# A change to a kernel

A Trainium2 kernel in raw Bass. Each change is traced through the code before it is run; then its result is given, and at the end why.

## The inputs

From the reference program:

~~~python
D_MODEL = 1024
BATCH = 1
SEQ = 512
DEPTH = 1
DEC_BATCH = 8
DEC_SEQ = 8
PAST_LEN = 4096
PAGE_SIZE = 128
PLE_DIM = 256
MIX_WIDTH = D_MODEL
MLSTM_WIDTH = MIX_WIDTH // 2
MLSTM_HEADS = 4
MLSTM_DH = MLSTM_WIDTH // MLSTM_HEADS
MLSTM_CHUNK = 64
POOL_WIDTH = MIX_WIDTH - MLSTM_WIDTH
POOL_WINDOWS = (2, 4, 8, 16)
POOL_GROUPS = len(POOL_WINDOWS)
POOL_GDIM = POOL_WIDTH // POOL_GROUPS
POOL_BUF = max(POOL_WINDOWS) - 1
IN_COLS = 4 * MLSTM_WIDTH + 2 * MLSTM_HEADS + POOL_WIDTH
N_EXPERTS = 64
TOP_K = 8
N_EXPERT_GROUPS = 8
TOPK_GROUPS = 4
EXPERT_FF = 256
SHARED_FF = 256
ROUTED_SCALE = 2.5
MOE_BLOCK = 1024
NORM_EPS = 1e-6
kernel_name = "hymba_mlstm_pool_moe_ple_step"
~~~

The reference program's inputs, by name, type and shape:

~~~text
x_prompt: float32 [1, 512, 1024]
x_sample: float32 [8, 8, 1024]
p_prompt: float32 [1, 1, 512, 256]
p_sample: float32 [1, 8, 8, 256]
state_C: float32 [1, 8, 4, 128, 128]
state_n: float32 [1, 8, 4, 128]
state_m: float32 [1, 8, 4]
state_pool: float32 [1, 8, 15, 512]
norm_mix_g: float32 [1, 1024]
w_in: float32 [1, 1024, 2568]
b_igate: float32 [1, 4]
b_fgate: float32 [1, 4]
head_norm_g: float32 [1, 512]
w_pool: float32 [1, 4, 128, 128]
pool_scale: float32 [1, 512]
w_out: float32 [1, 1024, 1024]
norm_ffn_g: float32 [1, 1024]
router_w: float32 [1, 1024, 64]
router_bias: float32 [1, 64]
ex_w1: float32 [1, 64, 1024, 256]
ex_w3: float32 [1, 64, 1024, 256]
ex_w2: float32 [1, 64, 256, 1024]
sh_w1: float32 [1, 1024, 256]
sh_w3: float32 [1, 1024, 256]
sh_w2: float32 [1, 256, 1024]
norm_ple_g: float32 [1, 1024]
w_ple_gate: float32 [1, 1024, 1024]
w_ple_proj: float32 [1, 256, 1024]
final_norm_g: float32 [1024]
~~~

## The kernel

This version passes the check below. Parts that the changes do not touch are left out, as marked.

~~~python
from contextlib import ExitStack
import concourse.bass as bass
from concourse import mybir
F32 = mybir.dt.float32
I32 = mybir.dt.int32
BF16 = mybir.dt.bfloat16
ALU = mybir.AluOpType
ACT = mybir.ActivationFunctionType
AX = mybir.AxisListType
P = 128
EPS = 1e-6
NEG = -1e30
# ... lines 13 to 77 left out
    return [NT - 1] + list(range(NT - 1))
def expert_steps(kinds):
    steps, p = [], 0
    for kind in kinds:
        if kind == "S":
            steps.append(("S", (p,), 0))
            p += 1
        elif kind == "Q":
            steps.append(("Q", (p, p + 1), 0))
            p += 2
        else:
            steps += [("P", (p, p + 1), 0), ("P", (p + 2, p + 1), 1), ("P", (p + 3, p + 1), 2)]
            p += 4
    return steps
def decoder_step(nc, x_prompt, x_sample, p_prompt, p_sample, state_C, state_n, state_m, state_pool,
                 norm_mix_g, w_in, b_igate, b_fgate, head_norm_g, w_pool, pool_scale, w_out,
                 norm_ffn_g, router_w, router_bias, ex_w1, ex_w3, ex_w2, sh_w1, sh_w3, sh_w2,
                 norm_ple_g, w_ple_gate, w_ple_proj, final_norm_g,
                 y_prompt, y_sample, C_prompt, n_prompt, m_prompt, pool_prompt,
                 C_sample, n_sample, m_sample, pool_sample):
    _, SEQ, DM = x_prompt.shape
    NB, DS, _ = x_sample.shape
    H = state_C.shape[2]
    NE = ex_w1.shape[1]
    FF = ex_w1.shape[3]
    PLE = p_prompt.shape[3]
    R = state_pool.shape[2]
    NP_ = SEQ // P
    NT = NP_ + 1
    NS = NB * DS
    T = SEQ + NS
    TH = T // 2
    TAIL = tail_order(NT)
    KT = DM // P
    MW = H * P
    DE = P + 1
    ROWS = [P] * NP_ + [NS]
    SEGP = R + SEQ
    SEGS = R + DS
    EXT = SEGP + NB * SEGS
    NG = 8
    K = 8
# ... lines 120 to 132 stand in the diff
        for p in places:
            ENDS[p] = n
    REFILL = {n: [] for n in range(HS)}
    holds = {HOMES[p]: p for p in range(5)}
    for p in range(5, HP + 5):
        was = holds[HOMES[p % HP]]
        REFILL[ENDS[was]].append(p)
        holds[HOMES[p % HP]] = p if p < HP else p - HP
    assert sorted(ENDS) == list(range(HP)) and sum(map(len, REFILL.values())) == HP
    LANES = {"S": 4, "P": 3, "Q": 2}
    SHARED_ORDER = [0, 1, NP_, 2, 3]
    NY = 2 * NP_ + 1
    SECOND = {10: (0, 1, 2), 21: (3,), 22: (4, 5), 33: (6, 7, 8)}
    assert [n for j in sorted(SECOND) for n in SECOND[j]] == list(range(NY))
    TE = NE + 7
    assert (SEQ, NS, DM, H, NE, FF, PLE, R) == (512, 64, 1024, 4, 64, 256, 256, 15)
    STORES = 1 + 1 + NB + 2 + 1 + NB + 2
    BLK = [0]
    for j in range(NP_):
        BLK.append(BLK[-1] + SEQ - P * j)
    ctx = ExitStack()
    with ctx:
        def sb(name, shape, dt=F32):
            return ctx.enter_context(nc.sbuf_tensor(name, shape, dt))
        def sem(name):
            return ctx.enter_context(nc.semaphore(name))
        def tok(i):
            return slice(P * i, P * i + ROWS[i])
        xs_dram = nc.dram_tensor("xs_dram", [T, DM], F32).ap()
        m_dram = nc.dram_tensor("m_dram", [H, SEQ], F32).ap()
        xs_quarter = xs_dram.rearrange("t (q n) -> (t q) n", q=4)
        y_dram = nc.dram_tensor("y_dram", [K * T + 2, DM], F32).ap()
        x = sb("x", [P, NT, DM])
        xT = sb("xT", [P, KT, T])
        mixpj = sb("mixpj", [P, NT * DM])
        mixT = mixpj[:, 0:KT * T].rearrange("p (c t) -> p c t", t=T)
        proj = mixpj[:, :].rearrange("p (i n) -> p i n", n=DM)
        ring = sb("ring", [P, 2, KT * 512])
        g_a = sb("g_a", [P, DM])
        wide = sb("wide", [P, 2 * DM])
        junk, g_b = wide[:, 0:DM], wide[:, DM:2 * DM]
        m_bc = [g_b[:, SEQ * b:SEQ * b + SEQ] for b in range(2)]
        ident = sb("ident", [P, P])
        tri = sb("tri", [P, P])
        before = sb("before", [P, P], BF16)
# ... lines 178 to 212 left out
        def ex(n):
            return carve("experts", n)[0]
# ... lines 215 to 276 left out
        rcnt = mx(H * 16).rearrange("p (g n) -> p g n", n=16)
        rcnt_i = mx(H * 16).bitcast(I32).rearrange("p (g n) -> p g n", n=16)
        kw = over(d_at, 2 * MW).rearrange("p (b j d) -> p b j d", j=NP_, d=P)
        kws = over(c_at, 2 * P).rearrange("p (h d) -> p h d", d=P)
        wp_raw, wp_at = carve("mixer", H * P)
        wp = wp_raw.rearrange("p (g d) -> p g d", d=P)
        Ds = over(wp_at, H * NS).rearrange("p (h t) -> p h t", t=NS)[0:NS]
        PTs = over(wp_at + H * NS, H * NS).rearrange("p (h t) -> p h t", t=NS)[0:NS]
        Cp = over(q_at + 2 * MW, H * DE).rearrange("p (h e) -> p h e", e=DE)
        n0nat = over(c_at + MW + H * NS, P)[0:NB * H, :]
        nout = over(c_at + MW + H * NS + P, 2 * P)[0:NB * H, :]
        pp_raw, pp_at = carve("mixer", 2 * MW)
        ppo = pp_raw[0:R, 0:MW]
        pso = pp_raw[0:NS, MW:2 * MW]
        low = [pp_raw[:, TH * m:TH * m + TH] for m in range(2)]
        fac = mx(6 * NT * H).rearrange("p (k i h) -> p k i h", i=NT, h=H)
        ha = over(q_at, 2 * MW).rearrange("p (b n) -> p b n", n=MW)
        WORDS = 2 * KT * FF
        homes = [ex(WORDS + 2 * DM) for _ in range(2)]
        xT_flat = xT[:, :, :].rearrange("p c t -> p (c t)")
        w13 = [ring[:, 0, :]] + [t[:, 0:WORDS] for t in homes] + [xT_flat[:, 0:WORDS], mixpj[:, 0:WORDS]]
        w13 = [t.rearrange("p (w c f) -> p w c f", w=2, f=FF) for t in w13]
        w2s = [ring[:, 1, 0:2 * DM], ring[:, 1, 2 * DM:4 * DM]] + [t[:, WORDS:] for t in homes] + [wide[:, :]]
        w2s = [t.rearrange("p (c n) -> p c n", n=DM) for t in w2s]
        NC = 5 * NT
        xgT_raw, xgT_at = carve("experts", 2 * DM)
        xgT = [xgT_raw[:, DM * k:DM * k + DM].rearrange("p (c t) -> p c t", t=P) for k in range(2)]
        np_w = ex(NE)[0:1, :]
        ex(2 * K * DM - TE * NC - used["experts"])
        table = ex(TE * NC).rearrange("p (e c) -> p e c", c=NC)
        tmod = table[:, :, 0:NT]
        tquo = table[:, :, NT:2 * NT]
        tpick = table[:, :, 2 * NT:NC].bitcast(BF16).rearrange("p e (i c) -> p e i c", c=6)
        xg = [ex(DM) for _ in range(2)]
        lower = ex(NG * NG).rearrange("p (a b) -> p a b", b=NG)
        top = ex(NT * K).rearrange("p (i k) -> p i k", k=K)
        ids, key_col, rank_col = (ex(1)[0:NE, :] for _ in range(3))
        revs = ex(NE)[0:NE, :]
        sh_at = anat_at - 2 * KT * FF
        assert used["experts"] <= sh_at and sh_at >= nb_at + H * DE
        og = [arena[:, sh_at + DM * k:sh_at + DM * k + DM] for k in range(2)]
        sw13 = arena[:, sh_at:anat_at].rearrange("p (w c f) -> p w c f", w=2, f=FF)
        ex(anat_at - used["experts"])
        hs = ex(FF)
        hh = ex(FF)
        hu = ex(FF)
        hT = ex(2 * P).rearrange("p (c t) -> p c t", t=P)
        cols = [ex(NC) for _ in range(2)]
        match32 = [ex(NT * P // 2).bitcast(BF16).rearrange("p (i q j) -> p i q j", q=4, j=32) for _ in range(2)]
        inq = [ex(NT * 4).rearrange("p (i a) -> p i a", a=4) for _ in range(2)]
        valq = [ex(NT * 4 * 6 // 2).bitcast(BF16).rearrange("p (i a c) -> p i a c", a=4, c=6) for _ in range(2)]
        picked = ex(4 * 6).rearrange("p (a c) -> p a c", c=6)
        colsx = ex(NC)
        matchx_raw = ex(NT * P // 2)
        matchx = matchx_raw.bitcast(BF16).rearrange("p (i q j) -> p i q j", q=4, j=32)
        rank_row, keys = (ex(NE)[0:NE, :] for _ in range(2))
        hits_raw = ex(NE)
        hits = hits_raw[0:NE, :]
        inqx = hits_raw[:, 0:NT * 3].rearrange("p (i a) -> p i a", a=3)
        valqx = hits_raw[:, NT * 3:NT * 3 + NT * 3 * 6 // 2].bitcast(BF16).rearrange("p (i a c) -> p i a c", a=3, c=6)
        np_k, np_c = keys[0:1, :].bitcast(I32), rank_row[0:1, :]
        rank_i, rev_i = (matchx_raw[0:NE, NE * k:NE * k + NE].bitcast(I32) for k in range(2))
        id_i = matchx_raw[0:NE, 2 * NE:2 * NE + 1].bitcast(I32)
        selb = ex(NT * NE // 2).bitcast(BF16).rearrange("p (i e) -> p i e", e=NE)
        sc_, bi_, t1_ = (g_a[:, NT * NE * k:NT * NE * (k + 1)].rearrange("p (i e) -> p i e", e=NE) for k in range(3))
        place_i, quo_i, mod_i = (t.bitcast(I32) for t in (sc_, bi_, t1_))
        rbias = g_a[:, 3 * NT * NE:3 * NT * NE + NE]
        sw2 = arena[:, sh_at + 2 * DM:sh_at + 4 * DM].rearrange("p (c n) -> p c n", n=DM)
        ptile = [xg[1][:, PLE * i:PLE * i + PLE] for i in range(NP_)] + [xgT_raw[:, 0:PLE]]
        sel_at = DM // 2
        t2_, sel_, gt_ = (xgT_raw[:, sel_at + NT * NE * k:sel_at + NT * NE * (k + 1)].rearrange("p (i e) -> p i e", e=NE)
                          for k in range(3))
        gs_ = xgT_raw[:, sel_at + 3 * NT * NE:sel_at + 3 * NT * NE + 8 * NT * NG].rearrange(
            "p (k i g) -> p k i g", i=NT, g=NG)
        assert sel_at + 3 * NT * NE + 8 * NT * NG <= 2 * DM and KT * (T + NE) <= NT * DM
        assert xgT_at + sel_at >= v_at and xgT_at + 2 * DM <= nb_at and NP_ * PLE <= DM and PLE <= sel_at
        hTs = [mixpj[:, WORDS + 2 * P * i:WORDS + 2 * P * (i + 1)] for i in range(3)] + [
            xT_flat[:, WORDS:WORDS + 2 * P], mixpj[:, WORDS + 6 * P:WORDS + 6 * P + 2 * NS]]
        hTs = [t.rearrange("p (c t) -> p c t", c=2) for t in hTs]
        rw = mixpj[:, KT * T:KT * T + KT * NE].rearrange("p (c e) -> p c e", e=NE)
        QS = NB * (NS + DS)
        qws = [xT_flat[:, QS * h:QS * h + QS] for h in range(H)]
        qwd = xT_flat[:, 0:H * QS].rearrange("p (h b s) -> p h b s", h=H, s=NS + DS)[:, :, :, 0:DS]
        w_pj = arena[:, sh_at + 2 * DM:sh_at + 4 * DM].rearrange("p (c h n) -> p c h n", c=2, h=2)
        pTp = g_a[:, 0:2 * SEQ].rearrange("p (c t) -> p c t", t=SEQ)
        pTs = pTs_raw[:, :].rearrange("p (c t) -> p c t", t=NS)
        def pT(i):
            return pTp[:, :, P * i:P * i + P] if i < NP_ else pTs
        place32 = [c[:, 0:NT] for c in cols]
        placeq = [c[:, NT:2 * NT] for c in cols]
        pick6 = [c[:, 2 * NT:NC].bitcast(BF16).rearrange("p (i c) -> p i c", i=NT) for c in cols]
        xs2 = [over(k_at + DM * b, DM) for b in range(2)]
        gsig = xg
        y8 = [arena[:, b * K * DM:(b + 1) * K * DM].rearrange("p (k n) -> p k n", n=DM) for b in range(2)]
        partf = sb("partf", [P, NT])
        tilef = sb("tilef", [P, NT])
        toki = sb("toki", [P, 2 * NT], I32)
        token = [sb(f"token{k}", [P, 4]) for k in range(2)]
        rowf = [sb(f"rowf{k}", [P, 1]) for k in range(2)]
        slot = [sb(f"slot{k}", [P, 4], I32) for k in range(DEPTH)]
        yrow = [sb(f"yrow{k}", [P, 1], I32) for k in range(DEPTH)]
        outrow = [sb(f"outrow{k}", [P, 1], I32) for k in range(2)]
        gate = [sb(f"gate{k}", [P, 1]) for k in range(DEPTH)]
        np_f = sb("np_f", [1, 4])
        np_i = sb("np_i", [1, 2], I32)
        bank = [ctx.enter_context(nc.psum_tensor(f"bank{k}", [P, 512], F32)) for k in range(8)]
# ... lines 383 to 393 left out
        filled = sem("filled")
# ... lines 395 to 422 left out
        (s_cols, s_inq, s_onehot, s_index, s_picked, s_gate, s_h, s_xgT, s_out1, s_silu, s_hT, s_out0,
         s_psel, s_mm1, s_pht, s_mm2) = (sem(n) for n in (
             "s_cols", "s_inq", "s_onehot", "s_index", "s_picked", "s_gate", "s_h", "s_xgT", "s_out1", "s_silu",
             "s_hT", "s_out0", "s_psel", "s_mm1", "s_pht", "s_mm2"))
# ... lines 427 to 442 left out
        def free_bank(pe, *key):
# ... lines 444 to 447 left out
            return bank[seat(g)]
        def full_bank(eng, *key):
            eng.wait_ge(filled, AT[key] + 1)
            return bank[seat(AT[key])]
# ... lines 452 to 477 left out
        def kind(j):
            return HALF[j % HS][0]
        def shares(j):
            return kind(j) != "S"
        def places(j):
            return [HP * (j // HS) + p for p in HALF[j % HS][1]]
        def turn_of(j):
            return HALF[j % HS][2]
        def joins(j):
            return kind(j) == "Q" or (kind(j) == "P" and turn_of(j) == 0)
        def depth(j):
            return j % STEPS % DEPTH
        def home(p):
            return HOMES[p % HP]
        def loads_before(p):
            q = p % HP
            return p // HP * LOADS[home(p)] + HOMES[0:q].count(home(p))
        Y_BANKS = (0, 1, 3)
        SHARED = [0]
        for j in range(2 * STEPS):
            SHARED.append(SHARED[-1] + joins(j))
# ... lines 499 to 502 left out
        def _(sp):
# ... lines 504 to 578 left out
            def load_shared(dst, w):
                for b in range(4):
                    sp.dma_start(dst[32 * b:32 * b + 32].rearrange("k (m a) f -> k m (a f)", a=2),
                                 by_quarters(w[0])[b]).then_inc(s_sh, 16)
            sp.wait_ge(s_stat, 16 * (1 + 1 + NB + 2))
            after(sp, "Ms", 1)
            load_shared(sw13[:, 1], sh_w3)
            def keep_xs(i):
                sp.wait_ge(s_xs, i + 1)
                sp.dma_start(xs_dram[P * i:P * i + ROWS[i], :], xs2[i % 2][0:ROWS[i], :]).then_inc(s_xsd[i % 2], 16)
            wait_drained(sp, "Cp", 3)
            sp.dma_start(C_prompt[0, 0].rearrange("h d e -> d h e"), Cp[:, :, 0:P]).then_inc(s_stat, 16)
            sp.wait_ge(s_ha, NP_)
            load_shared(sw13[:, 0], sh_w1)
            keep_xs(0)
            keep_xs(1)
            keep_xs(2)
            wait_drained(sp, "C", 3, 2)
            for b in range(NB):
                sp.dma_start(C_sample[0, b].rearrange("h d e -> d h e"), C0[:, b, :, 0:P]).then_inc(s_stat, 16)
            keep_xs(3)
            def load13(k, e):
                for w, src in enumerate((ex_w1, ex_w3)):
                    sp.dma_start(w13[k][:, w],
                                 src[0, bass.ds(e, 1)].rearrange("a (p c) f -> p (a c) f", c=KT)).then_inc(s_w13[k], 16)
            def load2(k, e):
                sp.dma_start(w2s[k], ex_w2[0, bass.ds(e, 1)].rearrange("a (p c) n -> p (a c) n", c=2)
                             ).then_inc(s_w2[k], 16)
            def expert(m):
                return sp.value_load(order[0:1, bass.ds(m, 1)], min_val=0, max_val=NE - 1)
            after(sp, "wo", NP_, 0)
            load13(home(0), NE - 1)
            load2(home(0), NE - 1)
            wait_drained(sp, "nout")
            sp.dma_start(n_sample[0].rearrange("b h d -> (b h) d"), nout[:, 0:P]).then_inc(s_stat, 16)
            sp.dma_start(n_prompt[0, 0], nout[0:H, P:2 * P]).then_inc(s_stat, 16)
            keep_xs(4)
            sp.wait_ge(s_ha, NT)
            for i in range(NP_):
                sp.dma_start(ptile[i], p_prompt[0, 0, P * i:P * i + P, :]).then_inc(s_p, 16)
            sp.dma_start(ptile[NP_][0:NS, :], p_sample[0].rearrange("b t n -> (b t) n")).then_inc(s_p, 16)
            sp.wait_ge(s_stat, 16 * STORES)
# ... lines 621 to 627 stand in the diff
                load2(home(p), NE - 1 - p)
            sp.dma_start(sw2, sh_w2[0].rearrange("(c p) n -> p c n", p=P)).then_inc(s_sh2, 16)
            sp.wait_ge(s_order, 2)
            sp.wait_ge(s_np, 1)
            passes = sp.value_load(np_i[0:1, 0:1], min_val=1, max_val=PASSES)
            def half_pass(done, place, stop):
                e = {}
                for n in range(HS + 1):
                    now = [p for p in REFILL[n] if p < stop] if n < HS else []
                    then = [p for p in REFILL[n - 1] if p < stop] if n else []
                    for p in now:
                        e[p] = expert(place(p))
                    if now:
                        sp.wait_ge(s_mm1, done + (n + 1))
                    for p in now:
                        load13(HOMES[p % HP], e[p])
                    if then:
                        sp.wait_ge(s_mm2, done + n)
                    for p in then:
                        load2(HOMES[p % HP], e[p])
            with sp.Fori(0, passes * 2 - 1) as h:
                half_pass(h * HS, lambda p: sp.snap((h * HP + p) % NE), HP + 5)
            more = sp.value_load(np_i[0:1, 1:2], min_val=0, max_val=PASSES - 1)
            half_pass(more * STEPS + HS, lambda p: HP + p, HP)
            sp.wait_ge(s_mm1, more * STEPS + (max(SECOND) + 1))
            for n in range(2):
                sp.dma_start(w_pj[:, :, n], w_ple_proj[0, :, 512 * n:512 * n + 512].rearrange("(c p) n -> p c n", p=P)
                             ).then_inc(s_pj, 16)
            final = {HOMES[p]: ENDS[p] + HS for p in range(HP)}
            sp.wait_ge(s_mm1, more * STEPS + (final[0] + 1))
            load_chunk("gt1")
            sp.wait_ge(s_mm2, more * STEPS + (max(final[0], final[1]) + 1))
            load_chunk("gt0")
            sp.wait_ge(s_mm2, more * STEPS + STEPS)
            sp.dma_start(g_b[:, :], bc(final_norm_g)).then_inc(s_gb, 16)
            for b in range(2):
                sp.wait_ge(s_scatter[b], passes * (STEPS // 2 * 16) + 16)
            yk = y_dram[0:K * T, :].rearrange("(t k) n -> t k n", k=K)
            ysample = y_dram[K * SEQ:K * T, :].rearrange("(p k) n -> p k n", k=4)
            for n in range(2):
                sp.dma_start(y8[0][:, 2 * n:2 * n + 2], ysample[:, 2 * n:2 * n + 2]).then_inc(s_ys[n], 16)
            for a, i in enumerate(TAIL):
# ... lines 670 to 687 left out
        def _(pool):
# ... lines 689 to 857 left out
            for what, ps, _ in HALF:
# ... lines 859 to 864 left out
            RANKS = {"S": FIXED - 1, "P": 4, "Q": NE - HP // 16 * 6}
# ... lines 866 to 868 left out
            for what, ps, n in HALF:
# ... lines 870 to 877 left out
            pool.iota(rank_i[:, 0:FIXED], pattern=[[1, FIXED]], base=0, channel_multiplier=0)
            pool.iota(id_i, pattern=[[0, 1]], base=0, channel_multiplier=1)
            pool.iota(rev_i[:, 0:NE - FIXED], pattern=[[-1, NE - FIXED]], base=NE - 1, channel_multiplier=0)
            link(pool.iota(rev_i[:, NE - FIXED:NE], pattern=[[1, FIXED]], base=1, channel_multiplier=0))
# ... lines 882 to 884 left out
            pool.tensor_scalar(revs[:, NE - FIXED:NE], revs[:, NE - FIXED:NE], float(1 << 16), None, ALU.mult
# ... lines 886 to 895 left out
            split(2, 2, NT, NE - FIXED, NE)
            split(2, 2, NT, 0, NE - FIXED)
# ... lines 898 to 945 left out
        def _(act):
# ... lines 947 to 1099 left out
            act.copy(tquo[:, 0:NE - FIXED, :].rearrange("p e i -> p i e"), quo_i[:, :, 0:NE - FIXED])
            act.copy(tmod[:, 0:NE - FIXED, :].rearrange("p e i -> p i e"), mod_i[:, :, 0:NE - FIXED]
# ... lines 1102 to 1127 left out
            with act.Fori(0, passes, 1) as r:
                def out(base, half, j):
# ... lines 1130 to 1132 left out
                    act.copy(og[b][:, 0:512], bank[5][:, :]).then_inc(s_out0, 1)
                def step(base, half, j, first=False):
                    act.wait_ge(s_mm1, base + (j + 1))
                    act.activation(hs, bank[2][:, 0:FF], ACT.Silu).then_inc(s_silu, 1)
# ... lines 1137 to 1139 left out
                    act.copy(hT, bank[4][:, 0:2 * P].rearrange("p (c t) -> p c t", t=P)).then_inc(s_hT, 1)
# ... lines 1141 to 1203 left out
        def _(dve):
# ... lines 1205 to 1760 left out
            def one_hot_common(n, e, w, lanes):
# ... lines 1762 to 1764 left out
                dve.tensor_tensor(inqx[:, :, 0:w], colsx[:, NT:2 * NT].unsqueeze(2).to_broadcast([P, NT, w]),
                                  lanes.unsqueeze(1).to_broadcast([P, NT, w]), ALU.is_equal).then_inc(s_inqx, 1)
                dve.tensor_tensor(matchx.rearrange("p i q j -> p i (q j)"),
                                  colsx[:, 0:NT].unsqueeze(2).to_broadcast([P, NT, P]),
                                  iotaf[:, :].unsqueeze(1).to_broadcast([P, NT, P]), ALU.is_equal)
                dve.wait_ge(s_inqx, n)
                dve.tensor_tensor(valqx[:, :, 0:w], inqx[:, :, 0:w].unsqueeze(3).to_broadcast([P, NT, w, 6]),
                                  colsx[:, 2 * NT:NC].bitcast(BF16).rearrange("p (i c) -> p i c", i=NT).unsqueeze(2)
                                  .to_broadcast([P, NT, w, 6]), ALU.mult)
            def one_hots(base, mixed, j, own, common):
                if joins(j):
                    w, lanes = (3, iotam[:, :]) if kind(j) == "P" else (2, iotar[:, :])
                    one_hot_common(mixed + SHARED[j + 1], common, w, lanes)
                w, lanes = {"S": (4, iotaq[:, :]), "P": (3, iotam[:, :]), "Q": (2, iotar[:, :])}[kind(j)]
                one_hot(base + (j + 1), j % 2, own, w, lanes).then_inc(s_onehot, 1)
            def index(at, k, b, t, done):
                got = b[:, 6 * t:6 * t + 24].rearrange("p (a c) -> p a c", c=6)
                dve.tensor_reduce(token[k % 2][:, :], got[:, :, 0:2], AX.X, ALU.add).then_inc(s_token, 1)
                dve.tensor_tensor(picked, got, diagq[:, :].unsqueeze(2).to_broadcast([P, 4, 6]), ALU.mult
                                  ).then_inc(s_picked, 1)
                dve.wait_ge(s_token, at)
                dve.tensor_scalar(slot[k][:, :], token[k % 2][:, :], 0.5, quarter[:, 0:1], ALU.mult, ALU.add
                                  ).then_inc(s_index, 1)
                dve.wait_ge(s_picked, at)
                dve.tensor_reduce(rowf[k % 2][:, :], picked[:, :, 0:3], AX.XY, ALU.add).then_inc(s_gate, 1)
                done(dve.tensor_reduce(gate[k][:, :], picked[:, :, 3:6], AX.XY, ALU.add))
                dve.wait_ge(s_gate, at)
                dve.tensor_scalar(yrow[k][:, :], rowf[k % 2][:, :], 8.0 * FAR, None, ALU.add)
            def first_index(j):
                index(j + 1, j, full_bank(dve, "pk", j), turn_of(j), lambda ins: drain("v", ins, "pk", j))
            def turned_rows(at, b):
                dve.wait_ge(s_gather[b], at)
                dve.transpose(xgT[b][:, :, :].rearrange("p c (a t) -> p a c t", t=32),
                              xg[b].rearrange("p (a c t) -> p a c t", c=KT, t=32)).then_inc(s_xgT, 1)
            heads = [NE - 1 - k for k in range(FIXED)]
            def table_of(es):
                link(dve.tensor_single_scalar(quo_i[:, :, es], place_i[:, :, es], 5, ALU.arith_shift_right))
                link(dve.tensor_copy(tquo[:, es, :].rearrange("p e i -> p i e"), quo_i[:, :, es]))
                link(dve.tensor_single_scalar(quo_i[:, :, es], place_i[:, :, es], 31, ALU.bitwise_and))
                link(dve.tensor_copy(tmod[:, es, :].rearrange("p e i -> p i e"), quo_i[:, :, es]))
            fixed, others = slice(NE - FIXED, NE), slice(0, NE - FIXED)
            b = full_bank(dve, "pos")
            pos = b[:, 0:NT * NE].rearrange("p (i e) -> p i e", e=NE)
            link(dve.scalar_tensor_tensor(out=t1_, in0=pos, scalar=1.0, in1=sel_, op0=ALU.add, op1=ALU.mult))
# ... lines 1809 to 1815 stand in the diff
                                     ).then_inc(s_keys, 1)
            drain("v", dve.tensor_reduce(np_f[0:1, 0:1], b[0:1, NT * NE:(NT + 1) * NE], AX.X, ALU.max), "pos")
            first_index(0)
            dve.wait_ge(s_keys, 1)
            link(dve.tensor_tensor(hits, keys, ident[0:NE, 0:NE], ALU.mult))
            link(dve.tensor_reduce(key_col, hits, AX.X, ALU.add))
            link(dve.tensor_scalar(hits, keys, key_col, None, ALU.is_gt))
            link(dve.tensor_reduce(rank_col, hits, AX.X, ALU.add))
            dve.tensor_scalar(hits, rank_row, rank_col, None, ALU.is_equal).then_inc(s_order, 1)
            link(dve.tensor_scalar(place_i[:, :, others], t1_[:, :, others], -1.0, None, ALU.add))
            link(dve.tensor_single_scalar(quo_i[:, :, others], place_i[:, :, others], 5, ALU.arith_shift_right))
            dve.tensor_single_scalar(mod_i[:, :, others], place_i[:, :, others], 31, ALU.bitwise_and
                                     ).then_inc(s_quo, 1)
# ... lines 1829 to 1835 stand in the diff
            first_index(1)
            dve.wait_ge(s_table, 1)
            dve.wait_ge(s_split, 3)
            one_hots(0, 0, 2, heads[3], None)
            link(dve.tensor_scalar(np_k[:, :], np_k[:, :], 6, 1023, ALU.arith_shift_right, ALU.bitwise_and))
            link(dve.tensor_copy(np_c[:, :], np_k[:, :]))
            link(dve.tensor_tensor(np_c[:, :], np_c[:, :], np_w[:, :], ALU.mult))
            link(dve.tensor_reduce(np_f[0:1, 3:4], np_c[:, :], AX.X, ALU.max))
            link(dve.tensor_tensor(np_f[0:1, 0:1], np_f[0:1, 0:1], np_f[0:1, 3:4], ALU.max))
            link(dve.tensor_scalar(np_f[0:1, 1:2], np_f[0:1, 0:1], -0.5, 1.0 / P, ALU.add, ALU.mult))
            link(dve.tensor_scalar(np_c[:, 0:PASSES - 1], iotaf[0:1, 1:PASSES], np_f[0:1, 1:2], None, ALU.is_lt))
            link(dve.tensor_reduce(np_f[0:1, 2:3], np_c[:, 0:PASSES - 1], AX.X, ALU.add))
            dve.tensor_copy(np_i[0:1, 1:2], np_f[0:1, 2:3])
            dve.tensor_scalar(np_i[0:1, 0:1], np_f[0:1, 2:3], 1.0, None, ALU.add).then_inc(s_np, 1)
            dve.wait_ge(s_silu_sh, NT)
            after(dve, "shT", 2)
            dve.tensor_tensor(hh, hu, hs, ALU.mult).then_inc(s_hsh, 1)
            turned_rows(64, 0)
            first_index(2)
            one_hots(0, 0, 3, heads[4], None)
            turned_rows(64, 1)
            heads += [expert(AHEAD - 1)]
            for k in range(AHEAD):
# ... lines 1859 to 1865 stand in the diff
            with dve.Fori(0, passes, 1) as r:
                def out(base, half, j):
                    b = (j + 1) % 2
                    dve.wait_ge(s_mm2, base + j)
                    dve.wait_ge(s_scatter[b], half + (j + 1) // 2 * 16)
                    dve.tensor_copy(outrow[b][:, :], yrow[depth(j - 1)][:, :])
                    dve.tensor_copy(og[b][:, 512:DM], bank[6][:, :]).then_inc(s_out1, 1)
                def add_second(ys, n):
                    dve.wait_ge(s_yf, ys + (n + 1))
                    b = bank[Y_BANKS[n % 3]]
                    if n == 0:
                        parts = [(x[0:NS, NP_, 0:512], b[0:NS, :]), (x[0:NS, NP_, 512:DM], b[NS:2 * NS, :])]
                    else:
                        c = 512 * ((n - 1) % 2)
                        parts = [(x[:, (n - 1) // 2, c:c + 512], b[:, :])]
                    for into, y in parts:
                        ins = dve.scalar_tensor_tensor(out=into, in0=y, scalar=in_first[0:y.shape[0], :], in1=into,
                                                       op0=ALU.mult, op1=ALU.add)
                    ins.then_inc(s_yd, 1)
                def step(base, half, rows, mixed, ys, j, first=False):
                    dve.wait_ge(s_silu, base + (j + 1))
                    dve.scalar_tensor_tensor(out=hh, in0=bank[2][:, FF:2 * FF], scalar=gate[depth(j)][:, 0:1],
                                             in1=hs, op0=ALU.mult, op1=ALU.mult).then_inc(s_h, 1)
                    if not first:
                        out(base, half, j)
                    for n in SECOND.get(j, ()):
                        add_second(ys, n)
                    dve.wait_ge(s_psel, base + (j + 1))
                    index(base + (j + 4), depth(j + 3), bank[7], turn_of(j + 3), lambda ins: None)
                    turned_rows(rows + (j // 2 + 2) * 64, j % 2)
                    own, common = (places(j + 4) + [None])[0:2]
                    one_hots(base, mixed, j + 4, expert(own), expert(common) if joins(j + 4) else None)
                for j in range(STEPS):
                    step(r * STEPS, r * (STEPS * 8), r * (STEPS * 32), r * SHARED[STEPS], r * NY, j, j == 0)
                out(r * STEPS, r * (STEPS * 8), STEPS)
                dve.wait_ge(s_onehot, r * STEPS + (STEPS + 4))
                dve.tensor_scalar(iotaq[:, :], iotaq[:, :], 4.0, None, ALU.add).then_inc(s_place, 1)
                dve.tensor_scalar(iotam[:, :], iotam[:, :], 3.0, None, ALU.add).then_inc(s_place, 1)
                dve.tensor_scalar(iotar[:, :], iotar[:, :], 2.0, None, ALU.add).then_inc(s_place, 1)
                dve.wait_ge(s_yd, r * NY + NY)
                dve.memset(in_first, 0.0).then_inc(s_place, 1)
                dve.wait_ge(s_place, r * 4 + 4)
# ... lines 1908 to 1985 left out
        def _(pe):
# ... lines 1987 to 2274 left out
            wo(3, 0)
            turn_x(2)
            sample_states(1)
            wo(3, 1)
            router(2)
            wait_drained(pe, "haT", 4)
            wo(4, 0)
            turn_x(3)
            wait_drained(pe, "C", H - 1, 2)
            b = free_bank(pe, "nout")
            pe.transpose(b[0:NB * H, 0:P], C0[:, :, :, P].rearrange("p b h -> p (b h)"), ident[:, :])
            pe.transpose(b[0:H, P:2 * P], Cp[:, :, P], ident[:, :]).then_inc(filled, 1)
            pe.wait_ge(s_sh, 16 * 8)
            first(0, 0, 3)
            router(3)
            first(0, 3, 5)
            turn_x(4)
            first(0, 5, KT)
            router(4)
            first(1)
            turn_h(0)
            first(NP_)
            def positions():
                pe.wait_ge(s_sel0, 2)
                b = free_bank(pe, "pos")
                for i in range(NT + 1):
                    for k in range(min(i + 1, NT)):
                        ins = pe.matmul(b[:, NE * i:NE * i + NE], before[:, :] if k == i else onesb[:, :],
                                        selb[:, k, :], start=(k == 0), stop=(k == min(i, NT - 1)))
                ins.then_inc(filled, 1)
            def pick(at, b, out, j, common):
                t, w = turn_of(j), LANES[kind(j)]
                pe.wait_ge(s_onehot, at)
                for i in range(NT):
                    ins = pe.matmul(out[:, 6 * t:6 * t + 6 * w], match32[b][:, i].rearrange("p q j -> p (q j)"),
                                    valq[b][:, i, 0:w].rearrange("p a c -> p (a c)"), start=(i == 0),
                                    stop=(i == NT - 1))
                if common:
                    wx = 3 if kind(j) == "P" else 2
                    for i in range(NT):
                        ins = pe.matmul(out[:, 6 * (w + t):6 * (w + wx)], matchx[:, i].rearrange("p q j -> p (q j)"),
                                        valqx[:, i, t:wx].rearrange("p a c -> p (a c)"), start=(i == 0),
                                        stop=(i == NT - 1))
# ... lines 2318 to 2324 stand in the diff
            first_pick(0)
            first(2, 7, KT)
            turn_h(NP_)
            pe.wait_ge(s_order, 1)
            b = free_bank(pe, "ord")
            pe.matmul(b[0:1, 0:NE], ids, hits, start=True, stop=True)
            pe.matmul(b[0:1, NE:2 * NE], key_col, hits, start=True, stop=True).then_inc(filled, 1)
            pe.wait_ge(s_p, 16 * NT)
            for i in range(NT):
                r = ROWS[i]
                b = free_bank(pe, "pT", i)
                for c in range(2):
                    ins = pe.transpose(b[:, P * c:P * c + r], ptile[i][0:r, P * c:P * c + P], ident[0:r, 0:r])
                ins.then_inc(filled, 1)
            first(3, 0, 4)
            first_pick(1)
            first(3, 4, KT)
            turn_h(2)
            first_pick(2)
            turn_h(3)
            pe.wait_ge(s_np, 1)
            passes = pe.value_load(np_i[0:1, 0:1], min_val=1, max_val=PASSES)
            for key, _ in GROUPS[AT["shT", 3] - 7:AT["shT", 3] + 1]:
                wait_drained(pe, *key)
            with pe.Fori(0, passes, 1) as r:
                def lanes(j):
                    n = P * LANES[kind(j)] // 4
                    return (slice(0, n), slice(n, P)) if shares(j) else (slice(0, P),)
                def in_lanes(b, j, lhs, rhs, start, stop):
                    if kind(j) != "P":
                        for t, p in zip(lanes(j), places(j)):
                            ins = pe.matmul(b[t, :], lhs[:, t], rhs(home(p)), start=start, stop=stop)
                        return ins
                    own, common = places(j)
                    for lane in range(4):
                        t = slice(LANE * lane, LANE * lane + LANE)
                        ins = pe.matmul(b[t, :], lhs[:, t], rhs(home(own if lane < 3 else common)), start=start,
                                        stop=stop)
                    return ins
                def mm2(base, r, j):
                    pe.wait_ge(s_hT, base + (j + 1))
                    for p in places(j):
                        pe.wait_ge(s_w2[home(p)], r * (LOADS[home(p)] * 32) + (loads_before(p) * 16 + 16))
                    for half in range(2):
                        n = slice(512 * half, 512 * half + 512)
                        for c in range(2):
                            ins = in_lanes(bank[5 + half], j, hT[:, c], lambda k: w2s[k][:, c, n], c == 0, c == 1)
                    ins.then_inc(s_mm2, 1)
                def second(ys, n):
                    if n >= 3:
                        pe.wait_ge(s_yd, ys + (n - 2))
                    else:
                        pe.wait_ge(s_sh2, 16)
                    b = bank[Y_BANKS[n % 3]]
                    if n == 0:
                        h = hTs[NP_]
                        two_lanes(b, lambda c: h[:, c], lambda c: sw2[:, c, 0:512], lambda c: sw2[:, c, 512:DM], 512, 2
                                  ).then_inc(s_yf, 1)
                        return
                    h, at = hTs[(n - 1) // 2], 512 * ((n - 1) % 2)
                    reduce_over(b[:, :], lambda c: h[:, c], lambda c: sw2[:, c, at:at + 512], 2).then_inc(s_yf, 1)
                def step(base, r, j):
                    b = j % 2
                    for n in SECOND.get(j, ()):
                        second(r * NY, n)
                    for p in places(j):
                        pe.wait_ge(s_w13[home(p)], r * (LOADS[home(p)] * 64) + (loads_before(p) * 32 + 32))
                    pe.wait_ge(s_xgT, base + (j + 1))
                    for c in range(KT):
                        wc = 2 * (c % 4) + c // 4
# ... lines 2395 to 2401 stand in the diff
                    for c in range(2):
                        ins = pe.transpose(bank[4][:, P * c:P * c + P], hh[:, c:FF:2], ident[:, :])
                    ins.then_inc(s_pht, 1)
                for j in range(STEPS):
                    step(r * STEPS, r, j)
                pe.wait_ge(s_out1, r * STEPS + (STEPS - 1))
                mm2(r * STEPS, r, STEPS - 1)
            def pj(i):
                r = ROWS[i]
                w = w_pj
                if i == NP_:
                    b = free_bank(pe, "pj", i, 0)
                    two_lanes(b, lambda c: pT(i)[:, c], lambda c: w[:, c, 0], lambda c: w[:, c, 1], 512, 2
                              ).then_inc(filled, 1)
                    return
                for n in range(2):
                    pj_half(i, n)
            def pj_half(i, n):
                b = free_bank(pe, "pj", i, n)
                leave_loop(seat(AT["pj", i, n]))
                reduce_over(b[:, :], lambda c: pT(i)[:, c], lambda c: w_pj[:, c, n], 2).then_inc(filled, 1)
            def leave_loop(k):
                if k == 5:
                    pe.wait_ge(s_out0, passes * STEPS)
                if k == 6:
                    pe.wait_ge(s_out1, passes * STEPS)
                if k == 7:
                    pe.wait_ge(s_gate, passes * STEPS + 3)
            def ysum():
                y = y8[0]
                b = free_bank(pe, "ysum")
                for n in range(2):
                    pe.wait_ge(s_ys[n], 16)
                    for k in range(2 * n, 2 * n + 2):
                        pe.matmul(b[0:NS, :], pairs[:, :], y[:, k, 0:512], start=(k == 0), stop=(k == 3))
                        ins = pe.matmul(b[NS:P, :], pairs[:, :], y[:, k, 512:DM], start=(k == 0), stop=(k == 3))
                ins.then_inc(filled, 1)
            def gate_part(i, n, c0, c1):
                r = ROWS[i]
                w = chunk(f"gt{n}").rearrange("p (c n) -> p c n", n=512)
                for c in range(c0, c1):
                    ins = pe.matmul(bank[seat(AT["gt", i, n])][0:r, :], xT[:, c, tok(i)], w[:, c, :], start=(c == 0),
# ... lines 2444 to 2490 left out
def kernel(**inputs):
# ... lines 2492 to 2502 left out
    heads, dh = inputs["state_n"].shape[2:]
# ... lines 2504 to 2506 left out
    for b in (batch, nb):
        shapes += [(depth, b, heads, dh, dh), (depth, b, heads, dh), (depth, b, heads), (depth, b, rows, width)]
# ... lines 2509 to 2513 left out
~~~

## The check

Each version is built for the chip and then run in the instruction-level simulator with its race detector on. The run must end, and the outputs must be finite and agree with the reference within bounds. A version can fail by a data race, a semaphore race, a deadlock, NaN or inf, wrong values, a read of memory that it has not written, or a refusal by the build. The simulator fills memory that was never written with NaN and refuses most reads of bytes that still belong to an earlier tile.

## Change 1, to the kernel above

~~~diff
--- before.py
+++ after.py
@@ -120,13 +120,13 @@
     LANE = 32
     PASSES = -(-T // (3 * LANE))
     AHEAD = 6
-    HALF = expert_steps("SPPPQPPPSQQ")
+    HALF = expert_steps("PSPPQPPPSQQ")
     HS = len(HALF)
     HP = NE // 2
     STEPS = 2 * HS
     DEPTH = 6
     FIXED = 5
-    HOMES = [0, 1, 2, 3, 4, 0, 1, 3, 2, 4, 0, 3, 1, 2, 4, 3, 0, 1, 2, 4, 3, 1, 0, 2, 4, 1, 3, 0, 2, 1, 3, 4]
+    HOMES = [0, 1, 2, 4, 3, 0, 2, 4, 1, 3, 0, 4, 1, 2, 3, 4, 0, 1, 2, 3, 4, 1, 0, 2, 3, 1, 4, 0, 2, 1, 4, 3]
     LOADS = [HOMES.count(k) for k in range(5)]
     ENDS = {}
     for n, (_, places, _) in enumerate(HALF):
@@ -621,7 +621,7 @@
             for b in range(2):
                 sp.wait_ge(s_xsd[b], 16 * (3 - b))
             after(sp, "x2T", NT - 1, 1)
-            for p in (1, 2, 4, 3):
+            for p in range(1, FIXED):
                 if home(p) == 3:
                     after(sp, "sh", NP_ - 1)
                 load13(home(p), NE - 1 - p)
@@ -1809,7 +1809,7 @@
             link(dve.tensor_scalar(place_i[:, :, fixed], t1_[:, :, fixed], -1.0, None, ALU.add))
             table_of(fixed)
             dve.wait_ge(s_split, 2)
-            one_hots(0, 0, 0, heads[0], None)
+            one_hots(0, 0, 0, heads[0], heads[1])
             dve.wait_ge(s_const, 5)
             count = b[0:NE, NT * NE:(NT + 1) * NE]
             dve.scalar_tensor_tensor(out=keys, in0=count, scalar=float(NE), in1=revs, op0=ALU.mult, op1=ALU.add
@@ -1829,7 +1829,7 @@
             b = full_bank(dve, "ord")
             dve.tensor_scalar(order[0:1, 0:NE], b[0:1, 0:NE], 0.25, None, ALU.add).then_inc(s_order, 1)
             drain("v", dve.tensor_scalar(np_k[:, :], b[0:1, NE:2 * NE], 0.25, None, ALU.add), "ord")
-            one_hots(0, 0, 1, heads[1], heads[2])
+            one_hots(0, 0, 1, heads[2], None)
             wait_drained(dve, "ord")
             dve.wait_ge(s_order, 2)
             heads += [expert(k) for k in range(FIXED, AHEAD - 1)]
@@ -1859,7 +1859,7 @@
                 row = table[:, bass.ds(heads[k], 1), :]
                 dve.tensor_copy(table[:, NE + k:NE + k + 1, 0:NT], row[:, :, 0:NT])
                 dve.tensor_scalar(table[:, NE + k:NE + k + 1, NT:2 * NT], row[:, :, NT:2 * NT],
-                                  (-4.0, -3.0, -3.0, -3.0, -3.0, -3.0)[k], None, ALU.add)
+                                  (-3.0, -3.0, -3.0, -3.0, -4.0, -3.0)[k], None, ALU.add)
                 dve.tensor_copy(table[:, NE + k:NE + k + 1, 2 * NT:NC], row[:, :, 2 * NT:NC])
             dve.wait_ge(s_np, 1)
             passes = dve.value_load(np_i[0:1, 0:1], min_val=1, max_val=PASSES)
@@ -2318,7 +2318,7 @@
                 return ins
             def first_pick(j):
                 b = free_bank(pe, "pk", j)
-                pick(j + 1, j % 2, b, j, j > 0).then_inc(filled, 1)
+                pick(j + 1, j % 2, b, j, True).then_inc(filled, 1)
             positions()
             turn_h(1)
             first(2, 0, 7)
@@ -2395,7 +2395,7 @@
                         ins = in_lanes(bank[2], j, xgT[b][:, c], lambda k: w13[k][:, :, wc, :], c == 0, c == KT - 1)
                     ins.then_inc(s_mm1, 1)
                     pe.wait_ge(s_gate, base + (j + 3))
-                    pick(base + (j + 4), (j + 3) % 2, bank[7], j + 3, joins(j + 3) or j == 0).then_inc(s_psel, 1)
+                    pick(base + (j + 4), (j + 3) % 2, bank[7], j + 3, joins(j + 3)).then_inc(s_psel, 1)
                     if j:
                         mm2(base, r, j - 1)
                     pe.wait_ge(s_h, base + (j + 1))
~~~

### Trace

1. Hunks in order.
 - `HALF` becomes "PSPPQPPPSQQ", with a new `HOMES`. This touches `ENDS`, `REFILL`, `LOADS`, the weight homes, `s_w13`, `s_w2`, `SHARED`.
 - The head loads run `range(1, FIXED)`.
 - `one_hots` for step 0 gains a common expert, `heads[1]`: `colsx`, `matchx`, `inqx`, `valqx`, `s_inqx`.
 - `one_hots` for step 1 takes own `heads[2]` and no common.
 - The next-pass offset -4.0 moves from k=0 to k=4.
 - `first_pick` always passes common True.
 - The loop's `pick` loses `or j == 0`.

2. Steps by hand. n0 P(0,1) turn 0; n1 P(2,1) turn 1; n2 P(3,1) turn 2; n3 S(4); n4 P(5,6); n7 P(9,10); n10 Q(13,14); n20 S(27); n21 Q(28,29); n22 Q(30,31). There are 6·3+2+3 = 23 steps and 24+2+6 = 32 places, so `HS` and `HP` do not move. `ENDS` starts 0:0, 1:2, 2:1, 3:2, 4:3.

3. Do any two live places share a home? The first five homes are 0,1,2,4,3. p5 takes home 0 after step 0, p6 home 2 after 1, p7 home 4 and p8 home 1 after 2, p9 home 3 after 3, p14 home 3 after 7, p18 and p19 after 10, p26 and p27 after 16, p30 and p31 after 19, p32 after 20, p33 and p34 after 21, p35 and p36 after 22. Each refill comes before its use (p9 at 7, p14 at 10, p33 at 23). `REFILL` holds 32 entries.

4. Can the refill waits lock up? At n=22 the queue waits for `s_mm1` 23, then loads w2 of p33 after `s_mm2` reaches 22. `mm2` of step 21 is issued inside step 22, and w2 of p33 is first needed by `mm2` of step 23, inside step 24. No cycle appears. `LOADS` is 6,7,6,6,7, sum 32, and `loads_before` counts the same list. `final` gives home 0 step 43 and home 1 step 44, which `load_chunk` waits for.

5. Head loads: places 1,2,3,4 now have homes 1,2,4,3. The old order (1,2,4,3) with homes equal to places also gave 1,2,4,3. The `after(sp, "sh", NP_ - 1)` guard still precedes the home 3 load, so `xT_flat` stays protected.

6. Offsets: places 0 to 3 belong to the first P and use `iotam`, which rises by 3; place 4 is S and uses `iotaq`, which rises by 4. Place 5 is P. The tuple (-3,-3,-3,-3,-4,-3) matches.

7. Loop pick: bank 7 keeps the common lanes. At turn 0 the common matmuls write columns 18:36, while the turn 1 own matmuls write 6:24 and `index` reads 6:30. So common is needed only where `joins`. At j=0 the loop picks step 3, now S, with no common lane. The removal closes. The first three picks use separate "pk" banks, so each needs the common matmuls itself.

8. `s_inqx`: `SHARED[1]` is 1, so the first common set waits for 1; the next is built for step 4 with `SHARED[5]` = 2. Each half joins 9 times, 18 per pass. Consistent. That step 4 set is built in loop step 0 after `s_psel` reports pick 3, and PE issued first_pick(2) well before. No overwrite there.

9. Step 0's common set is written earlier than before. `matchx_raw` also holds `rank_i`, `rev_i` and `id_i`, written by Pool iotas. Can the DVE write of `matchx` hit a Pool read of them? The printed order is the iotas, then the `revs` work, then `split(2, 2, NT, NE - FIXED, NE)`, and DVE waits `s_split` 2 before the write; but the `s_const` 5 wait now comes after it. The readers of `rank_i` and `id_i` and the increments of `split` are left out, so this stays possible and undecided.

10. `valqx` and `inqx` live in `hits_raw`: `inqx` is words 0:15, `valqx` words 15:60 (5·3·6/2 = 45 words). `hits` is `hits_raw[0:64, 0:64]`. Does a `hits` write fall between building and last use of the common set? DVE order: `one_hots(0, 0, 0, heads[0], heads[1])`, keys, `first_index(0)`, then `link(dve.tensor_tensor(hits, keys, ident[0:NE, 0:NE], ALU.mult))`, two more writes up to `is_equal` with `s_order`, then `full_bank(dve, "ord")` and `one_hots(0, 0, 1, heads[2], None)`.

11. For pick 0 this is safe: `first_index(0)` waits for `full_bank(dve, "pk", 0)`, so PE has read `valqx` before `hits` is written.

12. Pick 1 is not. `first_pick(1)` calls `pick(2, 1, b, 1, True)`, with t=1, w=3, and reads `valqx[:, i, 1:3]`. PE reaches it after `pe.wait_ge(s_order, 1)` and after the "ord" matmuls, so `hits` certainly stands in those bytes. Nothing rebuilds `valqx`: `joins(1)` and `joins(2)` are false, and step 3's `one_hots` is S. Pick 2 reads lane 2 of the same stale area. Formerly the set was built in `one_hots(0, 0, 1, ...)`, after the "ord" bank was full.

13. Is it a race? PE's reads follow the DVE writes through `s_order` and `s_onehot`, so this overwrite is ordered; the data are simply wrong.

14. Contents seen. On partitions 0 to 63, `hits` is fp32 0 or 1, which as bf16 is 0, or 1.0 in the upper half at odd c. So the common lane of steps 1 and 2, which holds ranks 32 to 95 of expert `NE - 2`, loses the tokens in partitions 0 to 63, and a few matched rows gain 1.0 in column 1, 3 or 5. Mean load is 576·8/64 = 72 rows per expert, so about 20 pairs are lost.

15. Where the loss goes. `index` gives a lost row a picked sum of 0, so `yrow` is `8.0 * FAR`, not its own row in `y_dram`. That (token, k) row is then scattered by no expert. `y_dram` is a fresh `nc.dram_tensor`, and no printed line initialises it; the tail reads all K rows of each token (`yk`, `ysample`) and adds them. Never-written DRAM is NaN in the simulator, so the tail's read of these rows meets NaN. If an unseen line cleared `y_dram`, the result would be finite and wrong instead.

16. Ranking: the overwrite of `valqx` by `hits` is certain on every schedule. Its expected face is NaN from unscattered `y_dram` rows, with finite wrong values second. The Pool alias of step 9 is only a possible race. Homes, refills and offsets hold. The forecast is failure with NaN.

Verdict before the run: it produces NaN or inf (chance of passing: 4 in 100).

### Result

The version produced NaN or inf.

~~~text
NonfiniteError: y_dram has 3072 nan elements, 1.171875%
~~~

## Trying a fix

Steps 12 and 15 found it. The 262144 elements implied by 1.171875% fit one `ysample` load, 128 by 2 by 1024; 3072 NaNs equal three unscattered rows. `hits` needs bytes outside `hits_raw`; `match32[1]` waits unused until "ord" is full.

~~~diff
--- before.py
+++ after.py
@@ -323,5 +323,6 @@
         hT = ex(2 * P).rearrange("p (c t) -> p c t", t=P)
         cols = [ex(NC) for _ in range(2)]
-        match32 = [ex(NT * P // 2).bitcast(BF16).rearrange("p (i q j) -> p i q j", q=4, j=32) for _ in range(2)]
+        match_raw = [ex(NT * P // 2) for _ in range(2)]
+        match32 = [t.bitcast(BF16).rearrange("p (i q j) -> p i q j", q=4, j=32) for t in match_raw]
         inq = [ex(NT * 4).rearrange("p (i a) -> p i a", a=4) for _ in range(2)]
         valq = [ex(NT * 4 * 6 // 2).bitcast(BF16).rearrange("p (i a c) -> p i a c", a=4, c=6) for _ in range(2)]
@@ -332,5 +333,5 @@
         rank_row, keys = (ex(NE)[0:NE, :] for _ in range(2))
         hits_raw = ex(NE)
-        hits = hits_raw[0:NE, :]
+        hits = match_raw[1][0:NE, 0:NE]
         inqx = hits_raw[:, 0:NT * 3].rearrange("p (i a) -> p i a", a=3)
         valqx = hits_raw[:, NT * 3:NT * 3 + NT * 3 * 6 // 2].bitcast(BF16).rearrange("p (i a c) -> p i a c", a=3, c=6)
~~~

The common set now survives until step 4 rebuilds it. `hits` takes 64 of the 320 words of `match32[1]`; its last reader is the "ord" matmul, which DVE awaits before `one_hots(0, 0, 1, heads[2], None)`. No space is added. The remaining risk is a left-out earlier user of those bytes, or the possible Pool alias of step 9, which the run did not report. A pass is likely. Chance of passing: 84 in 100.

The patched version passed the check.

The pass confirms that giving `hits` other bytes than `valqx` removes the NaN. It cures the fault: the common set stays whole through picks 1 and 2, no part of the change is given up, and no wait is added. That `match32[1]` is unused before "ord" rests partly on left-out lines; the pass supports it. The patched version was not run on a chip.

## Why change 1 failed

The deciding rule comes from the code: the contents of a buffer must stay intact until its last reader has read them. Before the change the set was built in `one_hots(0, 0, 1, heads[1], heads[2])`, after the "ord" bank was full, hence after the last use of `hits`.

The accesses of `hits` and `valqx` are ordered, so a chip would also lose the rows and add whatever those DRAM rows held (not run).

The trace in hindsight. Steps 10 to 15 decided it. The result settles step 15's alternative: nothing had filled the `y_dram` rows that were read.

Step 9's possible race on `matchx_raw` rested on left-out readers and on the left-out increments of `split` and `s_const`. The patched version keeps `dve.wait_ge(s_const, 5)` after the first `one_hots` and passed with the race detector on, so no race showed there. Which wait orders those readers stays unseen.

Step 14's 20 lost pairs is an estimate for expert `NE - 2` from the mean load; the message counts NaN elements, and its total fits one `ysample` load.

To carry over. When a change builds a buffer earlier and keeps it for several readers, list every other name carved from the same bytes. Check that none is written over bytes that a later read of the buffer still needs, and that the earlier build overwrites nothing that is still to be read.
